# A change to a kernel

A Trainium2 kernel in raw Bass. Each change is traced through the code before it is run; then its result is given, and at the end why.

## The inputs

From the reference program:

~~~python
D_MODEL = 1024
BATCH = 1
SEQ = 1024
DEPTH = 1
DEC_BATCH = 8
DEC_SEQ = 4
PAST_LEN = 2048
PAGE_SIZE = 128
DH = 64
NSA_H = 8
NSA_KVH = 2
NSA_R = NSA_H // NSA_KVH
CMP_L = 32
CMP_S = 16
CMP_HID = 128
SEL_L = 64
SEL_N = 16
WIN = 512
SSD_H = 8
SSD_P = 64
SSD_INNER = SSD_H * SSD_P
SSD_G = 2
SSD_N = 64
SSD_CONV = 4
SSD_CONV_DIM = SSD_INNER + 2 * SSD_G * SSD_N
SSD_CHUNK = 128
DIL_PAIRS = ((128, 1), (512, 4), (2048, 16))
DIL_HG = 4
DIL_H = DIL_HG * len(DIL_PAIRS)
MEM_LEN = 256
MEM_H = 4
MEM_DH = 64
D_FF = 2816
FFN_CONV = 3
Q_BLOCK = 128
EPS = 1e-6
NEG = -1.0e30
FORCE_BONUS = 1.0e4
IN_SIZES = (NSA_H * DH, 6 * NSA_KVH * DH, 3 * NSA_H, SSD_INNER, SSD_CONV_DIM, SSD_H, 3 * DIL_H * DH, 3 * D_MODEL)
IN_COLS = sum(IN_SIZES)
kernel_name = 'hybrid_nsa_ssd_dilated_decoder_step'
~~~

The reference program's inputs, by name, type and shape:

~~~text
x_prompt: float32 [1, 1024, 1024]
x_sample: float32 [8, 4, 1024]
cache_nsa_kv: float32 [1, 160, 128, 4, 2, 64]
cache_nsa_win: float32 [1, 8, 512, 2, 2, 64]
state_ssm: float32 [1, 8, 8, 64, 64]
state_ssd_conv: float32 [1, 8, 3, 768]
cache_dil_w128: float32 [1, 8, 128, 2, 4, 64]
cache_dil_w512: float32 [1, 8, 512, 2, 4, 64]
cache_dil_w2048: float32 [1, 8, 2048, 2, 4, 64]
cache_mem_kv: float32 [1, 8, 256, 2, 4, 64]
state_ffn_conv: float32 [1, 8, 2, 5632]
page_table: int32 [8, 16]
mem_prompt: float32 [1, 256, 1024]
norm_g: float32 [1, 6, 1024]
w_in: float32 [1, 1024, 7968]
nsa_pe: float32 [1, 2, 32, 64]
nsa_cmp_w1: float32 [1, 2, 2048, 128]
nsa_cmp_w2: float32 [1, 2, 128, 64]
ssd_conv_w: float32 [1, 4, 768]
ssd_conv_b: float32 [1, 768]
ssd_dt_bias: float32 [1, 8]
ssd_a_log: float32 [1, 8]
ssd_d: float32 [1, 8]
ssd_norm_g: float32 [1, 512]
w_br_a: float32 [1, 512, 1024]
w_br_b: float32 [1, 512, 1024]
w_br_c: float32 [1, 256, 1024]
w_out: float32 [1, 1024, 1024]
mem_norm_g: float32 [1, 1024]
w_mq: float32 [1, 1024, 256]
w_mkv: float32 [1, 1024, 512]
w_mo: float32 [1, 256, 1024]
ffn_w_up: float32 [1, 1024, 5632]
ffn_conv_w: float32 [1, 3, 5632]
ffn_conv_b: float32 [1, 5632]
ffn_w_down: float32 [1, 2816, 1024]
~~~

## The kernel

This version passes the check below. Parts that the changes do not touch are left out, as marked.

~~~python
from contextlib import ExitStack
import numpy as np
import concourse.bass as bass
from concourse import mybir
F32 = mybir.dt.float32
I32 = mybir.dt.int32
ALU = mybir.AluOpType
ACT = mybir.ActivationFunctionType
AX = mybir.AxisListType
P = 128
D = 1024
DK = D // P
# ... lines 13 to 18 left out
PAST = 2048
# ... lines 20 to 25 left out
WIN = 512
# ... lines 27 to 81 left out
class Lane:
    def __init__(self, steps, pe=None, act=None, dve=None, pool=None, sp=None):
        self.steps = steps
        self.pe, self.act, self.dve, self.pool, self.sp = pe, act, dve, pool, sp
# ... lines 86 to 92 left out
        for program in own:
            for _ in program:
                pass
    with nc.Block() as block:
        @block.tensor
        def _(pe):
            turns(pe, [lane.pe for lane, _, _ in plan])
        @block.scalar
        def _(act):
            turns(act, [lane.act for lane, _, _ in plan])
        @block.vector
        def _(dve):
            turns(dve, [lane.dve for lane, _, _ in plan])
        @block.gpsimd
        def _(pool):
            turns(pool, [lane.pool for lane, _, _ in plan])
        @block.sync
        def _(sp):
            turns(sp, [lane.sp for lane, _, _ in plan])
def dense_lane(nc, st, u_T, ins, proj, graw, blocks):
    per, ring, third = 9, 4, TOK // 3
    wide_w = max([n * DK for kind, _, n in blocks if kind == "proj"] + [DK * 3 * P])
    wide_o = max([n for kind, _, n in blocks if kind == "proj"] + [third])
    w = st.sb("w", [P, 2, wide_w])
    ob = st.sb("ob", [P, ring, wide_o])
    ps = [st.ps(f"ps{i}", [P, 512]) for i in range(2)]
    w_in = [st.sem("w0_in"), st.sem("w1_in")]
    product = st.sem("product")
    copied = [st.sem("copied_act"), st.sem("copied_dve")]
    stored = [st.sem(f"stored{i}") for i in range(ring)]
    w_k = ins["w_in"][0].rearrange("(k p) n -> p k n", p=P)
    w_gate = ins["w_in"][0, :, C_MG:COLS].rearrange("(k p) (b n) -> p k b n", p=P, b=3)
    units = per * len(blocks)
    loads, before = [3 if kind == "gate" else 1 for kind, _, _ in blocks], [0, 0]
    landed = []
    for i, n in enumerate(loads):
        before[i % 2] += 16 * n
        landed.append(before[i % 2])
    def view(i):
        kind, _, n = blocks[i]
        if kind == "proj":
            return w[:, i % 2, 0:DK * n].rearrange("p (k n) -> p k n", n=n)
        return w[:, i % 2, 0:DK * 3 * P].rearrange("p (k b n) -> p k b n", b=3, n=P)
    def shape(i, j):
        kind, _, n = blocks[i]
        return (TILES[j][1], n) if kind == "proj" else (P, third)
    def load(sp, i):
        kind, a, n = blocks[i]
        if kind == "proj":
            sp.dma_start(view(i), w_k[:, :, a:a + n]).then_inc(w_in[i % 2], 16)
        else:
            for b in range(3):
                sp.dma_start(view(i)[:, :, b, :], w_gate[:, :, b, a * P:(a + 1) * P]).then_inc(w_in[i % 2], 16)
    def store(sp, u):
        i, j = divmod(u, per)
        kind, a, n = blocks[i]
        rows, cols = shape(i, j)
        sp.wait_ge(copied[u % 2], u // 2 + 1)
        if kind == "proj":
            r0 = TILES[j][0]
            sp.dma_start(proj[r0:r0 + rows, a:a + n], ob[0:rows, u % ring, 0:n]).then_inc(stored[u % ring], 16)
        else:
            b, c = divmod(j, 3)
            sp.dma_start(graw[b, a * P:(a + 1) * P, c * third:(c + 1) * third],
                         ob[:, u % ring, 0:third]).then_inc(stored[u % ring], 16)
    def pe_program(pe):
        for u in range(units):
            i, j = divmod(u, per)
            kind, a, n = blocks[i]
            rows, cols = shape(i, j)
            if j == 0:
                pe.wait_ge(w_in[i % 2], landed[i])
            if u >= 2:
                pe.wait_ge(copied[u % 2], u // 2)
            for k in range(DK):
                if kind == "proj":
                    r0 = TILES[j][0]
                    mm = pe.matmul(ps[u % 2][0:rows, 0:cols], u_T[:, k, r0:r0 + rows], view(i)[:, k, :],
                                   start=(k == 0), stop=(k == DK - 1))
                else:
# ... lines 173 to 178 stand in the diff
        for u in range(units):
            if u % 2 == side:
                i, j = divmod(u, per)
                rows, cols = shape(i, j)
                eng.wait_ge(product, u + 1)
                if u >= ring:
                    eng.wait_ge(stored[u % ring], 16 * (u // ring))
# ... lines 186 to 191 stand in the diff
            i, j = divmod(u, per)
            if j == 1 and i + 1 < len(blocks):
                if i >= 1:
                    sp.wait_ge(product, per * i)
                load(sp, i + 1)
# ... lines 197 to 206 stand in the diff
        junk = st.sb("junk", [P, D])
        ss = st.sb("ss", [P, 4, 2])
        grow = st.sb("grow", [DK, P])
        gcol = st.sb("gcol", [P, DK])
        ps = [st.ps(f"ps{i}", [P, 4, P]) for i in range(4)]
        gain_in, x_in = st.sem("gain_in"), [st.sem("x_in0"), st.sem("x_in1")]
        squared, meaned, rooted, scaled = st.sem("squared"), st.sem("meaned"), st.sem("rooted"), st.sem("scaled")
        turned, copied = st.sem("turned"), st.sem("copied")
        gain_turned, gain_ready = st.sem("gain_turned"), st.sem("gain_ready")
        n = len(tiles)
        with nc.Block() as block:
            @block.sync
            def _(sp):
                sp.dma_start(grow[:, :], gain).then_inc(gain_in, 16)
                for t, (r0, m) in enumerate(tiles):
                    if t >= 2:
                        sp.wait_ge(turned, 2 * (t - 1))
                    sp.dma_start(xt[0:m, t % 2, :], rows_of(t)).then_inc(x_in[t % 2], 16)
            @block.scalar
            def _(act):
                for t, (r0, m) in enumerate(tiles):
                    act.wait_ge(x_in[t % 2], 16 * (t // 2 + 1))
                    if t >= 1:
                        act.wait_ge(squared, t)
                    if t >= 2:
                        act.wait_ge(scaled, 2 * (t - 1))
                    act.activation(junk[0:m, :], xt[0:m, t % 2, :], ACT.Square,
                                   accum_out=ss[0:m, 0, t % 2:t % 2 + 1]).then_inc(squared, 1)
                    act.wait_ge(meaned, t + 1)
                    act.activation(ss[0:m, 2, t % 2:t % 2 + 1], ss[0:m, 1, t % 2:t % 2 + 1],
                                   ACT.Sqrt).then_inc(rooted, 1)
            @block.vector
            def _(dve):
                dve.wait_ge(gain_turned, 1)
                dve.tensor_copy(gcol[:, :], ps[3][:, 0, 0:DK]).then_inc(gain_ready, 1)
                dve.wait_ge(gain_ready, 1)
                def copy_out(t):
                    r0, m = tiles[t]
                    for j in range(2):
                        dve.wait_ge(turned, 2 * t + j + 1)
                        dve.tensor_tensor(out_T[:, 4 * j:4 * j + 4, r0:r0 + m], ps[(2 * t + j) % 4][:, :, 0:m],
                                          wide(gcol[:, 4 * j:4 * j + 4], m), ALU.mult).then_inc(copied, 1)
                for t, (r0, m) in enumerate(tiles):
                    s = t % 2
                    dve.wait_ge(squared, t + 1)
                    dve.tensor_scalar(ss[0:m, 1, s:s + 1], ss[0:m, 0, s:s + 1], 1.0 / D, EPS,
                                      ALU.mult, ALU.add).then_inc(meaned, 1)
                    if t >= 1:
                        copy_out(t - 1)
                    dve.wait_ge(rooted, t + 1)
                    dve.reciprocal(ss[0:m, 3, s:s + 1], ss[0:m, 2, s:s + 1]).then_inc(scaled, 1)
                    dve.wait_ge(scaled, 2 * t + 1)
                    dve.tensor_scalar(xt[0:m, s, :], xt[0:m, s, :], ss[0:m, 3, s:s + 1], None,
                                      ALU.mult).then_inc(scaled, 1)
                copy_out(n - 1)
            @block.tensor
            def _(pe):
                pe.wait_ge(gain_in, 16)
                pe.transpose(ps[3][:, 0, 0:DK], grow[:, :], ident[0:DK, 0:DK]).then_inc(gain_turned, 1)
                pe.wait_ge(gain_ready, 1)
                for t, (r0, m) in enumerate(tiles):
                    pe.wait_ge(scaled, 2 * t + 2)
                    for j in range(2):
                        u = 2 * t + j
                        if u >= 4:
                            pe.wait_ge(copied, u - 3)
                        for k in range(4):
                            mm = pe.transpose(ps[u % 4][:, k, 0:m], xt[0:m, t % 2, (4 * j + k) * P:(4 * j + k + 1) * P],
                                              ident[0:m, 0:m])
                        mm.then_inc(turned, 1)
def cache_moves(ins, proj, outs):
    moves = []
    kv = slice(C_KV, C_KV + 4 * KVH * DH)
    win = slice(C_KV + 4 * KVH * DH, C_KV + 6 * KVH * DH)
    def flat(ap):
        return ap.rearrange("l b r s h d -> (l b) r (s h d)")
    moves.append((outs["nsa_kv_prompt"].rearrange("l b r s h d -> (l b r) (s h d)"), proj[0:SEQ, kv]))
    moves.append((outs["nsa_kv_sample"].rearrange("l b r s h d -> (l b r) (s h d)"), proj[SEQ:TOK, kv]))
    moves.append((flat(outs["nsa_win_prompt"])[0], proj[SEQ - WIN:SEQ, win]))
    o = flat(outs["nsa_win_sample"])
# ... lines 287 to 313 left out
def copies_lane(moves, moved):
# ... lines 315 to 318 left out
    return Lane(len(moves), act=act_program)
def attention_lane(nc, st, rounds, n_tables, scale_table, ident, transfers):
# ... lines 321 to 329 left out
    after = {first_task[i] - 1: i for i in range(1, len(rounds))}
    unit0 = [0]
    for t in tasks:
        unit0.append(unit0[-1] + len(t["units"]))
# ... lines 334 to 344 left out
    nk_of = [sum(k.shape[1] for k, _ in t["units"]) for t in tasks]
# ... lines 346 to 367 left out
    def pe_program(pe):
# ... lines 369 to 383 left out
        def score(n):
            task = tasks[n]
            for i, (k, _) in enumerate(task["units"]):
# ... lines 387 to 448 left out
    def dve_program(dve):
        def bias(n):
# ... lines 451 to 458 left out
            for i, (k, table) in enumerate(task["units"]):
# ... lines 460 to 465 left out
            least = -1.0e20 if len(task["units"]) == 1 else row_max[:, n, 1:2]
# ... lines 467 to 501 left out
    def sp_program(sp):
# ... lines 503 to 514 left out
    return Lane(len(preps) + 1 + 3 * nt, pe_program, act_program, dve_program, pool_program, sp_program)
def nsa_prompt_lane(nc, st, ins, proj, kc_T, vc, oa_T, ident):
# ... lines 517 to 553 left out
    def units(i):
# ... lines 555 to 580 left out
    for r, i in steps:
        unit0.append(unit0[-1] + len(units(i)))
        group0.append(group0[-1] + len(blocks(i)))
    def n_units(s):
        return len(units(steps[s][1])) if s < n else 0
# ... lines 586 to 594 left out
    def pe_program(pe):
# ... lines 596 to 601 left out
        def score(s, j):
# ... lines 603 to 607 left out
            parts = units(i)[j]
# ... lines 609 to 698 left out
    def dve_program(dve):
        def bias(s, j):
# ... lines 701 to 706 left out
            parts = units(i)[j]
# ... lines 708 to 774 left out
    def sp_program(sp):
# ... lines 776 to 799 left out
    return Lane(len(preps) + 1 + sum(subs(s) for s in range(n)), pe_program, act_program, dve_program, pool_program, sp_program)
def dil_prompt_lane(nc, st, ins, proj, o_dil, ident):
# ... lines 802 to 833 left out
    for n in range(n_rounds):
# ... lines 835 to 839 left out
        for hh in range(2):
            r, table = slice(hh * DH, (hh + 1) * DH), 2 * n + hh
            for t in range(PT):
                kind = 0 if t == 0 else 2 - t % 2
                task = dict(q=q_T[r, s, t * P:(t + 1) * P], table=table,
                            units=[(k_T[r, s, t * P:(t + 2) * P], scaled[:, table % 2, kind, :])],
# ... lines 846 to 888 left out
def compress_lane(nc, st, ins, proj, kc_T, vc, ident):
# ... lines 890 to 924 left out
    def sp_program(sp):
# ... lines 926 to 964 left out
    def pe_program(pe):
# ... lines 966 to 1070 left out
    return Lane(1 + SUB * seqs, pe_program, act_program, dve_program, pool_program, sp_program)
def ssd(nc, ins, outs, proj, y_b, ident, beside):
# ... lines 1073 to 1076 left out
    with Stage(nc, "ssd") as st:
# ... lines 1078 to 1408 left out
        def sp_program(sp):
# ... lines 1410 to 1445 left out
        lane = Lane(5 * (CH + 1), chunks(pe_chunk), chunks(act_chunk), chunks(dve_chunk), chunks(pool_chunk), sp_program)
# ... lines 1447 to 1495 left out
def nsa_sample_lane(nc, st, ins, proj, kc_T, vc, o_cmp, o_sel, o_win, ident):
# ... lines 1497 to 1541 left out
    units = [misc, [(0, WIN, c_win + DT)]] + [[(0, 512, c_sel + 512 * i)] for i in range(PAST // 512)]
    adds = sum(len(u) for u in units)
# ... lines 1544 to 1560 left out
    def pe_program(pe):
# ... lines 1562 to 1569 left out
        def score(n, u, slot):
# ... lines 1571 to 1577 left out
            done = sum(len(x) for x in units[:u - 1]) if u >= 2 else 0
# ... lines 1579 to 1593 left out
        for n in range(DB):
# ... lines 1595 to 1604 left out
            for u in range(len(units)):
# ... lines 1606 to 1669 left out
    def dve_program(dve):
        dve.wait_ge(const_in, 64)
        dve.wait_ge(cleared, 3)
        for n in range(DB):
# ... lines 1674 to 1681 left out
            def bias(u):
                dve.wait_ge(scores, n * len(units) + u + 1)
                for c, m, dst in units[u]:
# ... lines 1685 to 1741 left out
    def sp_program(sp):
# ... lines 1743 to 1775 left out
    return Lane(SUB * DB, pe_program, act_program, dve_program, pool_program, sp_program)
# ... lines 1777 to 2044 left out
def merge_branches(nc, ins, graw, o_T, mix_T):
    third, ring = TOK // 3, 6
    with Stage(nc, "mix") as st:
# ... lines 2048 to 2057 left out
        with nc.Block() as block:
            @block.sync
            def _(sp):
                for m in range(DK):
# ... lines 2062 to 2072 left out
            def _(pe):
                for m in range(DK):
# ... lines 2075 to 2086 left out
            def _(act):
                for m in range(DK):
# ... lines 2089 to 2093 left out
            def _(dve):
                for m in range(DK):
# ... lines 2096 to 2190 left out
def ffn_up(nc, ins, outs, u_T, g_T, ident):
# ... lines 2192 to 2201 left out
    with Stage(nc, "ffn") as st:
        w = st.sb("w", [P, 2, DK, 2, P])
# ... lines 2204 to 2230 left out
        with nc.Block() as block:
# ... lines 2232 to 2247 left out
            def _(pe):
# ... lines 2249 to 2253 left out
                with pe.Fori(0, NB // 2) as it:
                    for slot in range(2):
# ... lines 2256 to 2261 left out
                        for u in range(6):
                            a, x = divmod(u, 3)
                            pe.wait_ge(h_copied, it * 16 + (8 * slot + copies[u]))
                            for k in range(DK):
                                mm = pe.matmul(ps[u][:, 0:chunk], w[:, slot, k, a, :], u_T[:, k, x * chunk:(x + 1) * chunk],
                                               start=(k == 0), stop=(k == DK - 1))
# ... lines 2268 to 2352 left out
def memory_kv(nc, ins, outs, m_T):
    cols = 2 * DG * DH
    with Stage(nc, "mkv") as st:
        w = st.sb("w", [P, DK, cols])
# ... lines 2357 to 2360 left out
        with nc.Block() as block:
# ... lines 2362 to 2369 left out
            def _(pe):
                pe.wait_ge(w_in, 16)
                for t in range(2):
                    for k in range(DK):
                        mm = pe.matmul(ps[t][:, :], m_T[:, k, t * P:(t + 1) * P], w[:, k, :], start=(k == 0), stop=(k == DK - 1))
# ... lines 2375 to 2380 left out
def memory_queries(nc, ins, u_T, q_T, q_s):
    HD = DG * DH
    chunk = TOK // 3
    with Stage(nc, "mq") as st:
        w = st.sb("w", [P, DK, HD])
# ... lines 2386 to 2388 left out
        with nc.Block() as block:
# ... lines 2390 to 2396 left out
            def _(pe):
                pe.wait_ge(w_in, 16)
                for k in range(DK):
                    mm = pe.matmul(ps[6][0:NS, 0:HD], u_T[:, k, SEQ:TOK], w[:, k, :], start=(k == 0), stop=(k == DK - 1))
                mm.then_inc(product, 1)
                for u in range(6):
                    c, x = divmod(u, 3)
                    for k in range(DK):
                        mm = pe.matmul(ps[u][:, 0:chunk], w[:, k, c * P:(c + 1) * P], u_T[:, k, x * chunk:(x + 1) * chunk],
                                       start=(k == 0), stop=(k == DK - 1))
# ... lines 2407 to 2415 left out
def cross_prompt(nc, ins, mem_kv, q_T, o_mem, ident):
    HD = DG * DH
    MT = MEM // P
    with Stage(nc, "xp") as st:
# ... lines 2420 to 2427 left out
        for h in range(DG):
            pair, r = h // 2, slice(h % 2 * DH, (h % 2 + 1) * DH)
            for t in range(PT):
                tasks.append(dict(q=q_T[r, pair, t * P:(t + 1) * P], units=[(k_T[r, pair, :], zero[:, :])], table=0,
# ... lines 2432 to 2487 left out
def decoder_step(nc, ins, outs):
# ... lines 2489 to 2524 left out
    with Stage(nc, "memory") as part:
        m_T = part.sb("m_T", [P, DK, MEM])
# ... lines 2527 to 2529 left out
    with Stage(nc, "mixer") as part:
        u_T = part.sb("u_T", [P, DK, TOK])
# ... lines 2532 to 2535 left out
        gates = [("gate", m, P) for m in range(DK)]
# ... lines 2537 to 2554 left out
    with Stage(nc, "merge") as part:
        mix_T = part.sb("mix_T", [P, DK, TOK])
# ... lines 2557 to 2560 left out
        project_out(nc, "out", mix_T, DK, ins["w_out"][0], g_row[1], x_rows, rows(x1))
    with Stage(nc, "cross") as part:
        q_T = part.sb("q_T", [P, 2, TOK])
        o_T = part.sb("o_T", [P, 2, TOK])
        with Stage(nc, "queries") as inner:
            u_T = inner.sb("u_T", [P, DK, TOK])
# ... lines 2567 to 2572 left out
    with Stage(nc, "feed") as part:
        g_T = part.sb("g_T", [P, FFK, TOK])
        with Stage(nc, "up") as inner:
            u_T = inner.sb("u_T", [P, DK, TOK])
# ... lines 2577 to 2670 left out
~~~

## The check

Each version is built for the chip and then run in the instruction-level simulator with its race detector on. The run must end, and the outputs must be finite and agree with the reference within bounds. A version can fail by a data race, a semaphore race, a deadlock, NaN or inf, wrong values, a read of memory that it has not written, or a refusal by the build. The simulator fills memory that was never written with NaN and refuses most reads of bytes that still belong to an earlier tile.

## Change 1, to the kernel above

~~~diff
--- before.py
+++ after.py
@@ -173,6 +173,8 @@
                     b, c = divmod(j, 3)
                     mm = pe.matmul(ps[u % 2][:, 0:cols], view(i)[:, k, b, :], u_T[:, k, c * third:(c + 1) * third],
                                    start=(k == 0), stop=(k == DK - 1))
+                if k == DK // 2 - 1:
+                    yield
             mm.then_inc(product, 1)
             yield
     def copy_out(eng, side):
@@ -186,6 +188,7 @@
                 (eng.copy if side == 0 else eng.tensor_copy)(ob[0:rows, u % ring, 0:cols],
                                                              ps[u % 2][0:rows, 0:cols]).then_inc(copied[side], 1)
             yield
+            yield
     def sp_program(sp):
         load(sp, 0)
         for u in range(units):
@@ -197,10 +200,11 @@
             if u >= 1:
                 store(sp, u - 1)
             yield
+            yield
         store(sp, units - 1)
         for s in range(ring):
             sp.wait_ge(stored[s], 16 * len(range(s, units, ring)))
-    return Lane(units, pe_program, lambda act: copy_out(act, 0), lambda dve: copy_out(dve, 1), None, sp_program)
+    return Lane(2 * units, pe_program, lambda act: copy_out(act, 0), lambda dve: copy_out(dve, 1), None, sp_program)
 def norm_transposed(nc, name, tiles, rows_of, gain, ident, out_T):
     with Stage(nc, name) as st:
         xt = st.sb("x", [P, 2, D])
~~~

### Trace

1. The diff by hunk.
 - Hunk 1: `pe_program` of `dense_lane` gains a `yield` after `k == DK // 2 - 1`, inside the accumulation into `ps[u % 2]`.
 - Hunk 2: `copy_out` gains a second `yield` per unit, after its existing one. It touches `product`, `stored`, `copied`, `ob` and `ps` only by position.
 - Hunk 3: `sp_program` gains a second `yield`, and the lane length goes from `units` to `2 * units`.

2. Do the counts agree? PE gives one yield at k=3 and one after `mm.then_inc(product, 1)`, so two per unit. ACT, DVE and SP also give two. With eight gate blocks, units = 72, so each engine has 144 steps and `Lane(2 * units, ...)` matches. No increment, wait value or shape moved, so the semaphore totals are unchanged.

3. Does the pause inside the accumulation damage the sum? Matmul k=0 has `start=True`, k=1..3 follow, another lane's matmuls may come next, then k=4..7 with `stop` at k=7. The Trainium skill's page on PSUM says a first matmul clears the bits of its own 2 KiB bank only. Here `ps` is `[P, 512]` fp32, which fills a bank. Another live tile therefore lies in another bank, and the bits of this one survive. The stationary operand is named again by each matmul. This place closes.

4. Bank reuse. Unit 2 waits `copied[0] >= 1`, unit 3 waits `copied[1] >= 1`, and unit 71 waits `copied[1] >= 35`, which is the copy of unit 69. These waits stand before k=0, ahead of the new pause. The copy of unit u waits `product >= u + 1`, and that increment is still on k=7. No copy can read a half sum.

5. SP side. At block i=1, j=1 (u=10, step 20) SP waits `product >= 9`. That needs unit 8, finished at PE step 17. `store(sp, 9)` at the same step needs `copied[1] >= 5`, from DVE step 18, which in turn needs PE step 19. Everything lies at or before step 20. The last store comes after step 143. SP adds no forward dependence.

6. Positions of product and copy, before the change. PE segment u issued all eight matmuls and the increment. ACT or DVE segment u waited `product >= u + 1`. Both had position u, so no wait looked forward in the shared order.

7. The same after the change. Unit 0: PE step 0 issues k=0..3, and step 1 issues k=4..7 and increments. ACT step 0 already waits `product >= 1`. Unit 36: PE steps 72 and 73, ACT wait at step 72. Unit 71: PE steps 142 and 143, DVE wait at step 142. Each copy now waits for a PE segment one dense step later.

8. Does the forward wait matter? `turns` builds each engine's stream from all lanes in the plan, so other lanes' segments can stand between dense steps 2u and 2u+1. Take unit 36. ACT stops at its dense step 72 until PE reaches dense step 73. PE must first run any attention segment placed between them. If such a segment waits for an ACT result whose segment is also placed between, ACT has not reached it. ACT waits for PE and PE for ACT, for ever. An odd unit makes the same ring through DVE.

9. Do other lanes have such dependences? `attention_lane` has `len(preps) + 1 + 3 * nt` steps, with PE, ACT, DVE, Pool and SP programs. Attention crosses engines: a score on PE, a softmax elsewhere, then PE again. The dilated lane's tasks run over heads and PT tiles, so its step count should exceed 144, and `nsa_prompt_lane` has its own steps. More than one such segment per dense gap is then likely. The plans, the merging rule and the exact attention waits are in left-out lines, so the ring cannot be completed from printed lines.

10. Could the queues hide it? The forward copy is issued on ACT or DVE ahead of the later attention instructions. The skill's PSUM page gives these queues as strict FIFO, so a blocked copy holds everything behind it. PE's matmuls also start in program order, so k=4..7 cannot pass a blocked matmul. If only one foreign segment lies in the gap and it uses results from earlier positions, the order is still satisfiable.

11. Weighing. Data, bank and semaphore counts close by steps 3 to 5. The one new hazard is the copy placed a step before its product, with other lanes' work in between. A deadlock is the forecast, short of certain because the merging lines are left out. Should it pass, the riskiest access is the copy of `ps[u % 2]`, held by `eng.wait_ge(product, u + 1)`.

Verdict before the run: it deadlocks (chance of passing: 40 in 100).

### Result

The version deadlocked.

~~~text
DeadlockException: Deadlock detected!
simulate(): machine quiescent with 40 timeline(s) still parked — deadlock:
  core 0 I-4329: parked on SemWait { wait: SyncWait { sync_type: semaphore, id: 169, ant_name: Some("nsas_copied_dve"), wait_mode: sem_ge_imm, wait_value: Some(5), wait_reg: None }, receive_overhead_ns: 29 }
  core 0 I-5720: parked on SemWait { wait: SyncWait { sync_type: semaphore, id: 154, ant_name: Some("d1_product"), wait_mode: sem_ge_imm, wait_value: Some(9), wait_reg: None }, receive_overhead_ns: 4 }
  core 0 I-6061: parked on SemWait { wait: SyncWait { sync_type: semaphore, id: 154, ant_name: Some("d1_product"), wait_mode: sem_ge_imm, wait_value: Some(8), wait_reg: None }, receive_overhead_ns: 11 }
  core 0 I-7251: parked on SemWait { wait: SyncWait { sync_type: semaphore, id: 156, ant_
~~~

## Trying a fix

Step 8 found the ring in its odd form: `d1_product` at 8 is unit 7's copy on DVE, issued at dense step 14 before PE's step 15 increments it. The `nsas_copied_dve` wait for 5 is likely PE's, between those steps; 9 is ACT's copy of unit 8.

~~~diff
--- before.py
+++ after.py
@@ -180,4 +180,5 @@
     def copy_out(eng, side):
         for u in range(units):
+            yield
             if u % 2 == side:
                 i, j = divmod(u, per)
@@ -188,5 +189,4 @@
                 (eng.copy if side == 0 else eng.tensor_copy)(ob[0:rows, u % ring, 0:cols],
                                                              ps[u % 2][0:rows, 0:cols]).then_inc(copied[side], 1)
-            yield
             yield
     def sp_program(sp):
~~~

The copy of unit u moves to dense step 2u + 1, where PE issues its increment. PE reuses the bank at step 2u + 4 and SP stores at step 2u + 2, both later. The copy's `stored` wait needs SP's step 2u - 6. Each engine still has two yields per unit, and no space changes. The remaining risk is a second fault from foreign matmuls inside the split sum, which bank separation makes unlikely. Chance of passing: 90 in 100.

The patched version passed the check.

The pass confirms that placing the copy at dense step 2u + 1 ends the deadlock; which engine was parked at the `nsas` wait rests on left-out lines and stays unproved. The patched version was not run on a chip. The patch cures the fault and gives up no part of the change: PE's pause inside the sum and two segments per unit remain. The printed SP lines need no like mending.

## Why change 1 failed

In a shared order of segments, a wait that stands in an earlier segment than the increment it counts deadlocks when a segment between the two makes the producing engine wait for work queued behind that wait; placing the wait no earlier than the increment rules this out. The rule comes from the code's segment order, plus the Trainium skill's page on PSUM, which gives the ScalarE and VectorE queues as strict FIFO. Before the change, one segment per unit on both sides kept product and copy together. Real semaphore waits in that order would hang a chip too (not run).

The trace in hindsight. The forecast was right. Step 7 decided it: each copy waits for a PE segment one dense step later. Step 8 turned that into a ring and noted that an odd unit closes it through DVE.

Steps 2, 4, 5, 7 and 9 took 72 units or 144 steps from the `gates` list, though the lane's own block list is left out. Step 8 rested on the unprinted body of `turns`. Step 9 guessed at attention and the dilated lane as neighbours; the message names an `nsas` semaphore instead. Its guess at step counts stays unproved. The result settles the doubt in step 10: the segments in the gap did close a ring. The pass of the patched version supports step 3, since the pause inside the sum stayed and the outputs agreed.

To carry over. When a producer's segment in an interleaved multi-engine schedule is split by a `yield`, check that each consumer's wait sits no earlier than the half that carries the increment. Equal step counts alone do not show this.
